# A change to a kernel

A Trainium2 kernel in raw Bass. Each change is traced through the code before it is run; then its result is given, and at the end why.

## The inputs

From the reference program:

~~~python
D_MODEL = 1024
BATCH = 1
SEQ = 256
DEPTH = 1
DEC_BATCH = 8
DEC_SEQ = 1
PAST_LEN = 1024
PAGE_SIZE = 128
N_HEADS = 16
N_KV_HEADS = 2
HEAD_DIM = 64
GROUP = N_HEADS // N_KV_HEADS
WINDOW = 128
ATTN_W = N_HEADS * HEAD_DIM
KV_W = N_KV_HEADS * HEAD_DIM
D_RNN = 1280
N_RNN_BLOCKS = 10
RNN_BLOCK = D_RNN // N_RNN_BLOCKS
CONV_W = 4
LRU_C = 8.0
N_EXPERTS = 32
TOP_K = 4
D_FF = 1024
SWIGLU_LIMIT = 7.0
SWIGLU_ALPHA = 1.702
MOE_BLOCK = 128
LN_EPS = 1e-5
DEEPNORM_ALPHA = (2 * DEPTH) ** 0.25
DEEPNORM_BETA = (8 * DEPTH) ** -0.25
PROJ_SPLITS = [ATTN_W, KV_W, KV_W, D_RNN, D_RNN, D_MODEL, D_MODEL]
PROJ_W = sum(PROJ_SPLITS)
kernel_name = "hybrid_swa_rglru_moe_deepnorm_step"
~~~

The reference program's inputs, by name, type and shape:

~~~text
x_prompt: float32 [1, 256, 1024]
x_sample: float32 [8, 1, 1024]
cache_k: float32 [1, 8, 128, 2, 64]
cache_v: float32 [1, 8, 128, 2, 64]
state_conv: float32 [1, 8, 3, 1280]
state_h: float32 [1, 8, 1280]
w_in: float32 [1, 1024, 5888]
attn_sinks: float32 [1, 16]
conv_w: float32 [1, 4, 1280]
conv_b: float32 [1, 1280]
rg_wa: float32 [1, 10, 128, 128]
rg_ba: float32 [1, 1280]
rg_wx: float32 [1, 10, 128, 128]
rg_bx: float32 [1, 1280]
rg_lambda: float32 [1, 1280]
w_attn_out: float32 [1, 1024, 1024]
w_rnn_out: float32 [1, 1280, 1024]
w_out: float32 [1, 1024, 1024]
ln1_g: float32 [1, 1024]
ln1_b: float32 [1, 1024]
w_router: float32 [1, 1024, 32]
b_router: float32 [1, 32]
w_up: float32 [1, 32, 1024, 2048]
b_up: float32 [1, 32, 2048]
w_down: float32 [1, 32, 1024, 1024]
b_down: float32 [1, 32, 1024]
ln2_g: float32 [1, 1024]
ln2_b: float32 [1, 1024]
~~~

## The kernel

This version passes the check below. Parts that the changes do not touch are left out, as marked.

~~~python
from collections import namedtuple
from contextlib import ExitStack
import numpy as np
import concourse.bass as bass
from concourse import mybir
F32 = mybir.dt.float32
F32R = mybir.dt.float32r
I32 = mybir.dt.int32
ALU = mybir.AluOpType
ACT = mybir.ActivationFunctionType
AX = mybir.AxisListType
P = 128
D = 1024
SEQ, DECB = 256, 8
T = SEQ + DECB
KD = D // P
TILES = [(0, 128), (128, 128), (256, 8)]
NH, NKV, HD = 16, 2, 64
# ... lines 19 to 21 left out
DR = 1280
RT = DR // P
CONV = 4
NE, TOPK, DFF = 32, 4, 1024
FT = 2 * DFF // P
LIMIT, SALPHA = 7.0, 1.702
ALPHA = 2.0 ** 0.25
EPS = 1e-5
PROJ = D + 2 * KVW + 2 * DR + 2 * D
CAP = 64
# ... lines 32 to 35 left out
NSTAT = 30
# ... lines 37 to 42 left out
SLOT = 2048
UPP = 4
PER = 6
NP = 10
XS = 64
LAST_PARTS = ((0, 2), (2, 3), (3, 4))
FIRST = ((0, 2), (2, 4), (4, 8))
C_ID, C_TRI = 0, 128
# ... lines 51 to 91 left out
    chunks, tiles = [], []
# ... lines 93 to 110 left out
    for n, (name, idx, _, _) in enumerate(tiles):
# ... lines 112 to 124 left out
def build(nc, a):
    chunks, tiles, order, NPC = plan()
# ... lines 127 to 133 left out
    with ExitStack() as whole:
        def sb(name, shape, dt=F32, scope=whole):
            return scope.enter_context(nc.sbuf_tensor(name, shape, dt))
        def sem(name):
            return whole.enter_context(nc.semaphore(name))
        pair = [whole.enter_context(nc.psum_tensor(f"pair{i}", [P, 2, 512], F32)) for i in range(4)]
        bank = [pair[i // 2][:, i % 2, :] for i in range(8)]
        GLU, LIN, GATH, TURN, ACTT, DOWN, SPOS, SGATE = bank
        const = sb("const", [P, C_KEEP])
        ident = const[:, C_ID:C_ID + P]
# ... lines 144 to 149 left out
        bx = sb("bx", [P, D])
# ... lines 151 to 162 left out
        sums = sb("sums", [P, 4])
# ... lines 164 to 227 left out
        xg = sb("xg", [P, 4, 2, CAP], scope=late)
        at = sb("at", [P, 4, 2, CAP], scope=late)
# ... lines 230 to 234 left out
        bsel = sb("bsel", [P, CAP], scope=late)
        gsb = sb("gsb", [P, 512], scope=late)
        sig = sb("sig", [P, 512], scope=late)
        lsb = sb("lsb", [P, 512], scope=late)
# ... lines 239 to 329 left out
        table_done = sem("table_done")
        table_ready = sem("table_ready")
        kv_stored = sem("kv_stored")
        bup_loaded = sem("bup_loaded")
        ln2_loaded = sem("ln2_loaded")
        half_used = sem("half_used")
        first_refill = sem("first_refill")
        last_part = [sem(f"last_part{i}") for i in range(len(LAST_PARTS))]
        v = sem("v")
        ring_loaded = [sem(f"ring_loaded{i}") for i in range(NP)]
        used_up = sem("used_up")
        onehot_ready = sem("onehot_ready")
        spread = sem("spread")
        gnew_ready = sem("gnew_ready")
        matched = sem("matched")
        bsel_ready = sem("bsel_ready")
        gathered = sem("gathered")
        gx_ready = sem("gx_ready")
        gx_turned = sem("gx_turned")
        xg_ready = sem("xg_ready")
        gt_ready = sem("gt_ready")
        presummed = sem("presummed")
        glu_done = sem("glu_done")
        glu_taken = sem("glu_taken")
        sig_ready = sem("sig_ready")
        gs_ready = sem("gs_ready")
        lin_taken = sem("lin_taken")
        act_ready = sem("act_ready")
        act_turned = sem("act_turned")
        at_ready = sem("at_ready")
        y_ready = sem("y_ready")
        combined = sem("combined")
        added = sem("added")
# ... lines 363 to 385 left out
        Blk = namedtuple("Blk", "first k last")
        LOOP_PAIR = NSTAT * PER
        def after(blk):
            return Blk(blk.first + 1, blk.k, False)
        def count(blk, per, extra):
            value = blk.first * per + extra
            return value if blk.k is None else blk.k * per + value
        def place(blk, i):
            if blk.last:
                q = LOOP_PAIR + PER + i
                rounds = blk.k + q // NP if q >= LOOP_PAIR + NP else q // NP + 1
            else:
                q = blk.first * PER + i
                rounds = q // NP + 1 if blk.k is None else blk.k + (q // NP + 1)
            return ring[q % NP], ring_loaded[q % NP], rounds * 16
# ... lines 401 to 404 left out
        EARLY = 5
        CH_ATT, CH_RNN = 24, 28
        X1_TO = ((4, 0), (5, 0), (4, 0), (5, 0), (1, 256))
        ORDER = (2, 0, 1)
        QUARTER = D // 4
        QUARTER_TO = (6, 2, 7, 1)
        RAW_TO = (0, 2, 0, 2)
# ... lines 412 to 418 stand in the diff
        def _(sp):
            wao = flat("w_attn_out").rearrange("(k p) n -> p k n", p=P)
            wro = flat("w_rnn_out").rearrange("(k p) n -> p k n", p=P)
            w_up = a["w_up"].rearrange("l e d n -> (l e d) n")
            w_down = a["w_down"].rearrange("l e d n -> (l e d) n")
            def used(c):
                if c < NPC:
# ... lines 426 to 432 left out
                else:
                    sp.wait_ge(x1_ready, 4)
            def expert_pair(blk, i, row0):
                dst, landed, _ = place(blk, i)
                if i < UPP:
                    src, k = w_up[bass.ds(row0 + i * 2 * P, 2 * P), :], 2
                else:
# ... lines 440 to 445 stand in the diff
                        w_down[bass.ds(row0 + (i - UPP) * 4 * P, 4 * P), :].rearrange("(p k) n -> p k n", p=P))
            for c, (kind, at0) in enumerate(chunks):
                if c >= RING:
                    used(c - RING)
                if kind == "win":
                    n0 = 0
                    if c == 0:
                        for i, ((k0, k1), done) in enumerate(zip(FIRST, first_part)):
                            sp.dma_start(slot(c)[:, k0 * 256:k1 * 256], a[f"w_first{i}"]).then_inc(done, 16)
# ... lines 455 to 468 left out
                for dst, src in pieces:
                    sp.dma_start(dst, src).then_inc(loaded[c % RING], 16)
                if c == 2:
                    sp.dma_start(ident, a["consts"][:, C_ID:C_ID + P]).then_inc(s_ident, 16)
# ... lines 473 to 476 left out
                if c == RING:
# ... lines 478 to 480 left out
                    sp.dma_start(bx[XS:XS + DECB, :], a["x_sample"][:, 0, :]).then_inc(s_x[2], 16)
                if c == RING + 1:
# ... lines 483 to 486 left out
                    for g in range(2):
                        sp.dma_start(bx[g * NE:(g + 1) * NE, :], flat("b_up")[:, g * DFF:(g + 1) * DFF]).then_inc(bup_loaded, 16)
                if c == CH_ATT:
# ... lines 490 to 493 left out
                    expert_pair(Blk(0, None, False), 0, 0)
                if CH_RNN <= c < CH_RNN + EARLY - 1:
                    sp.wait_ge(y_rnn_ready, 1)
                    sp.wait_ge(pack_ready, 1)
                    expert_pair(Blk(0, None, False), c - CH_RNN + 1, 0)
            sp.wait_ge(merged_ready, 8)
            sp.wait_ge(pack_stored, 16)
            for b in range(NSTAT):
                for i in range(PER):
                    q = b * PER + i
                    if q < EARLY:
                        continue
                    if q > NP:
                        sp.wait_ge(used_up, q - NP + 1)
# ... lines 508 to 511 left out
                    if q == 3 * PER:
# ... lines 513 to 516 left out
                    if q == NP:
                        dst, src = refill_parts(Blk(b, None, False), i, b * D)
                        sp.wait_ge(half_used, 1)
                        sp.dma_start(dst[:, 0:2, :], src[:, 0:2, :]).then_inc(first_refill, 16)
                        sp.wait_ge(used_up, 1)
                        sp.dma_start(dst[:, 2:4, :], src[:, 2:4, :]).then_inc(place(Blk(b, None, False), i)[1], 16)
                        continue
                    expert_pair(Blk(b, None, False), i, b * D)
# ... lines 525 to 527 left out
            with sp.Fori(0, n) as k:
                e = sp.value_load(tablei[0:1, bass.ds(column + k, 1)], min_val=0, max_val=NE - 1)
                row0 = e * D
                for i in range(PER):
                    sp.wait_ge(used_up, k * PER + ((NSTAT - 1) * PER + i + 1))
                    expert_pair(Blk(NSTAT, k, False), i, row0)
            for i in range(PER):
                q = LOOP_PAIR + PER + i
                if q < LOOP_PAIR + NP:
# ... lines 537 to 548 stand in the diff
            for q in range(4):
                c = slice(q * QUARTER, (q + 1) * QUARTER)
                for i, name in enumerate(("ln2_g", "ln2_b")):
                    sp.dma_start(ln2[32 * q:32 * q + 32, 2 * D + i * QUARTER:2 * D + (i + 1) * QUARTER],
                                 a[name][:, c].partition_broadcast(32)).then_inc(ln2_loaded, 16)
            for t in range(2):
                sp.wait_ge(fin_ready, t + 1)
                sp.dma_start(a["o_yp"][0, t * P:(t + 1) * P, :], tokens(t)).then_inc(y_out, 16)
            sp.wait_ge(fin_ready, 3)
            sp.dma_start(a["o_ys"], lsb[:, 0:QUARTER]).then_inc(y_out, 16)
            sp.wait_ge(y_out, 48)
        @block.gpsimd
        def _(pool):
# ... lines 562 to 577 left out
        def _(act):
            for i, (k0, k1) in enumerate(FIRST):
                act.dma_start(xT[:, k0:k1, :], a[f"xT{i}"]).then_inc(s_xT[i], 16)
            act.wait_ge(warm_ready, 1)
            act.activation(warm[:, :], warm[:, :], ACT.Copy)
            def turned_x(g, frm, col, ready, value, done):
                act.wait_ge(ready, value)
                if g < 4:
                    t, d0 = g // 2, 4 * (g % 2)
                    act.activation(xT[:, d0:d0 + 4, t * P:(t + 1) * P],
                                   bank[frm][:, :].rearrange("p (d n) -> p d n", d=4), ACT.Copy).then_inc(done, 1)
                else:
                    act.activation(xT[:, :, SEQ:T], bank[frm][:, col:col + 64].rearrange("p (d n) -> p d n", d=KD),
                                   ACT.Copy).then_inc(done, 1)
            def exps(n):
                act.wait_ge(max_ready, n + 2)
                for par_ in range(2):
                    h = 2 * n + par_
                    for blk, c in ((0, slice(0, 128)), (1, slice(128, 384))):
# ... lines 597 to 600 left out
            for what, n in order:
                if what == "tile":
                    name, idx, _, _ = tiles[n]
                    ps = bank[n % 4][:, 0:T]
                    act.wait_ge(tile_done, n + 1)
                    if name == "kv":
                        ins = act.activation((kT if idx == 0 else vT)[:, :], ps, ACT.Copy)
                    elif name == "q":
                        ins = act.activation(qT[:, idx, :], ps, ACT.Copy, scale=HD ** -0.5)
                    elif name == "xr":
                        act.activation(xrp[:, idx, 3:3 + SEQ], ps[:, 0:SEQ], ACT.Copy)
                        ins = act.activation(xrs[:, idx, :], ps[:, SEQ:T], ACT.Copy)
                    elif name in ("r", "i"):
# ... lines 614 to 616 left out
                        ins = act.activation((rg if name == "r" else ig)[:, idx, :], ps, ACT.Identity,
                                             bias=par[:, col:col + 1])
                    else:
                        ins = act.activation({"yr": yr, "ga": ga, "gb": gb}[name][:, idx, :], ps, ACT.Copy)
                    ins.then_inc(tile_evac, 1)
                elif what == "kvturn":
                    act.wait_ge(lam_in, 1)
                    act.activation(lamt[:, 2, :], lamt[:, 1, :], ACT.Exp, scale=-1.0).then_inc(lam_exp, 1)
# ... lines 625 to 627 left out
                    act.activation(v8[:, :], bank[7][0:DECB, 0:P], ACT.Copy).then_inc(kv_ready, 1)
# ... lines 629 to 645 left out
                elif what == "gate" and n == 0:
                    act.wait_ge(tile_evac, N_GATES)
                    act.activation(rg[:, :, :], rg[:, :, :], ACT.Sigmoid).then_inc(gates_done, 1)
# ... lines 649 to 653 left out
                    act.activation(ig[:, :, :], ig[:, :, :], ACT.Sigmoid).then_inc(gates_done, 1)
# ... lines 655 to 660 left out
                elif what == "gate":
                    act.wait_ge(ratio_ready, 1)
                    act.activation(sg[:, :, :], sg[:, :, :], ACT.Sqrt, scale=2.0).then_inc(root_done, 1)
# ... lines 664 to 667 left out
                elif what == "sample":
# ... lines 669 to 672 left out
                    elif n == 3:
                        act.wait_ge(s_pv, 1)
                        act.activation(o8, bank[5][:, 0:256].rearrange("p (i k) -> p i k", i=2), ACT.Copy).then_inc(s_oc, 1)
            act.wait_ge(tile_evac, NT1)
            act.activation(ga[:, :, :], ga[:, :, :], ACT.Sigmoid).then_inc(gates_done, 1)
            act.activation(gb[:, :, :], gb[:, :, :], ACT.Sigmoid).then_inc(gates_done, 1)
            def root(t, ready, value, done):
                r = rows_of(t)
                act.wait_ge(ready, value)
                act.activation(sd[r, t:t + 1], mv[r, t, 1:2], ACT.Sqrt, bias=epsc[r, :]).then_inc(done, 1)
# ... lines 683 to 690 left out
            for q in range(4):
                act.activation(small[:, q * QUARTER:(q + 1) * QUARTER], bank[1][32 * q:32 * q + DECB, 0:QUARTER], ACT.Copy)\
# ... lines 693 to 698 left out
            for q in range(4):
                act.wait_ge(raw_turned, q + 1)
                act.activation(xT[:, 2 * q:2 * q + 2, P:SEQ], bank[RAW_TO[q]][:, 0:256].rearrange("p (d n) -> p d n", d=2),
                               ACT.Copy).then_inc(raw_copied, 1)
# ... lines 703 to 705 left out
            def take_gather(blk):
                act.wait_ge(gathered, count(blk, 1, 1))
                act.activation(gx[:, :], GATH[:, :], ACT.Copy).then_inc(gx_ready, 1)
            def take_turned(blk):
                act.wait_ge(gx_turned, count(blk, 1, 1))
                act.activation(xg[:, :, :, :].rearrange("p j h n -> p (j h n)"), TURN[:, :], ACT.Copy)\
                    .then_inc(xg_ready, 1)
            def take_y(blk):
                act.wait_ge(used_up, count(blk, PER, PER))
                act.activation(ysb[:, :], DOWN[:, :], ACT.Copy).then_inc(y_ready, 1)
            def sigmoid(blk):
                act.wait_ge(glu_taken, count(blk, 1, 1))
                act.activation(sig[:, :], gsb[:, :], ACT.Sigmoid, scale=SALPHA).then_inc(sig_ready, 1)
            def take_act(blk):
                act.wait_ge(act_turned, count(blk, 1, 1))
                act.activation(at[:, :, :, :].rearrange("p j h n -> p (j h n)"), ACTT[:, :], ACT.Copy)\
                    .then_inc(at_ready, 1)
            def run(blk):
                sigmoid(blk)
                take_act(blk)
# ... lines 726 to 728 left out
            take_gather(Blk(0, None, False))
            turned_x1(2, 4)
            take_turned(Blk(0, None, False))
            turned_x1(3, 5)
            act.activation(warm[:, :], warm[:, :], ACT.Sigmoid)
            for b in range(NSTAT):
                run(Blk(b, None, False))
            act.wait_ge(table_ready, 1)
            n = loop_count(act)
# ... lines 738 to 746 stand in the diff
                                      bias=0.0 if bias is None else bias, accum_out=to)
            x1 = pair[FINAL[1]][:, :, :].rearrange("p a n -> p (a n)")
            act.wait_ge(final_done, 2)
            moved_sum(x1, tokens(1), negm2[:, 0:1], -1.0 / D, None).then_inc(own_sum, 1)
            root(0, var2_ready, 1, sd2_ready)
            act.wait_ge(own_sum, 1)
            moved_sum(x1, tokens(1), sums[:, 1:2], 1.0, negm2[:, 0:1]).then_inc(own_sum, 1)
            act.wait_ge(final_done, 3)
            moved_sum(QUARTERS, gsb[:, 0:QUARTER], sums[:, 2:3], -1.0 / D, None).then_inc(part_summed, 1)
            act.wait_ge(own_sum, 2)
            act.activation(sd[:, 1:2], sums[:, 1:2], ACT.Sqrt, scale=1.0 / D, bias=epsc[:, :]).then_inc(sd2_ready, 1)
            act.wait_ge(all_summed, 1)
            act.activation(negm2[:, 1:2], LIN[:, 0:1], ACT.Copy).then_inc(own_sum, 1)
            act.wait_ge(own_sum, 3)
            act.wait_ge(part_summed, 1)
            moved_sum(QUARTERS, gsb[:, 0:QUARTER], sums[:, 3:4], 1.0, negm2[:, 1:2]).then_inc(part_summed, 1)
            act.wait_ge(all_summed, 2)
            act.activation(sd[:, 2:3], LIN[:, 8:9], ACT.Sqrt, scale=1.0 / D, bias=epsc[:, :]).then_inc(sd2_ready, 1)
        @block.tensor
        def _(pe):
            def stay_busy(n):
                for _ in range(n):
                    pe.matmul(bank[7][:, 0:P], ones[:, :], ones[:, :], start=True, stop=True)
            def turn_x(g, to, col, done):
                if g < 4:
                    t, d0 = g // 2, 4 * (g % 2)
                    for j in range(4):
                        last = pe.transpose(bank[to][:, j * P:(j + 1) * P], xtok[:, t, (d0 + j) * P:(d0 + j + 1) * P],
                                            ident)
                else:
                    r = rows_of(2)
                    for d in range(KD):
                        last = pe.transpose(bank[to][:, col + d * 8:col + d * 8 + 8], bx[r, d * P:(d + 1) * P], ident[r, r])
                last.then_inc(done, 1)
            pe.wait_ge(ones_ready, 1)
            stay_busy(8)
            def scores(n):
# ... lines 784 to 787 left out
                for q0, c0, width in ((0, 0, 128), (P, 128, 256)):
                    for par_ in range(2):
                        r = slice(par_ * 64, par_ * 64 + 64)
# ... lines 791 to 793 left out
            def weigh(n):
# ... lines 795 to 797 left out
                for to, blk, part, first, last in ((6, 0, 0, True, True), (7, 0, 1, True, False), (7, 1, 2, False, True)):
                    for par_ in range(2):
                        ins = pe.matmul(bank[to][par_ * 64:par_ * 64 + 64, 384:512], vtok[:, blk, g * HD:(g + 1) * HD],
                                        pT[:, par_, part * P:(part + 1) * P], start=first, stop=last)
                ins.then_inc(pv_done, 1)
# ... lines 803 to 821 left out
            for what, n in order:
# ... lines 823 to 841 left out
                elif what == "kvturn":
# ... lines 843 to 846 left out
                    pe.transpose(bank[7][0:DECB, 0:P], vT[:, SEQ:T], ident).then_inc(kv_turned, 1)
# ... lines 848 to 886 left out
            for m in range(16):
# ... lines 888 to 891 left out
                if m < 8:
                    c, half = CH_AO + m // 2, m % 2
                    w, src, kk = slot(c).rearrange("p (k n) -> p k n", k=KD), oT, KD
                else:
                    c, half = CH_RO + m - 8, 0
                    w, src, kk = slot(c)[:, 0:DR].rearrange("p (k n) -> p k n", k=RT), yr, RT
# ... lines 898 to 1018 left out
            def gather_tile(t, first, last):
                for h in range(2):
                    ins = pe.matmul(GATH[h * CAP:(h + 1) * CAP, :], onehot[:, t, :], xtok[:, t, h * 512:(h + 1) * 512],
                                    start=first, stop=last)
                return ins
            def gather(blk):
                pe.wait_ge(onehot_ready, count(blk, 1, 1))
                gather_tile(0, True, False)
                gather_tile(1, False, False)
            def row_group(g, to, first, last):
                r = slice(32 * g, 32 * g + 32)
                for h in range(2):
                    ins = pe.matmul(to[h * CAP:(h + 1) * CAP, :], bsel[r, :], bx[r, h * 512:(h + 1) * 512],
                                    start=first, stop=last)
                return ins
            def biases_and_samples():
                row_group(0, GLU, True, False)
                row_group(1, LIN, True, False)
                row_group(2, GATH, False, True).then_inc(gathered, 1)
            def routes():
                r = slice(96, 128)
                for c, to in ((0, SPOS), (512, SGATE)):
                    for h in range(2):
                        last = pe.matmul(to[h * CAP:(h + 1) * CAP, 0:T], bsel[r, :], bx[r, c:c + T], start=True, stop=True)
# ... lines 1043 to 1046 left out
            def turn_gathered(blk):
                pe.wait_ge(gx_ready, count(blk, 1, 1))
                for j in range(4):
                    first = (j // 2) * 2 * P + j % 2
                    last = pe.transpose(TURN[:, j * P:(j + 1) * P], gx[:, first:first + 2 * P - 1:2], ident)
                last.then_inc(gx_turned, 1)
            def landed(blk, i):
                _, s, value = place(blk, i)
                pe.wait_ge(s, value)
            def up_rows(blk, i, row, to, first_col):
                w, _, _ = place(blk, i)
                for h in range(2):
                    c = row * 2 * DFF + first_col + h * 512
                    last = pe.matmul(to[h * CAP:(h + 1) * CAP, :], xg[:, 2 * (i % 2) + row, i // 2, :], w[:, c:c + 512],
                                     start=False, stop=i == UPP - 1 and row == 1)
                return last
            def up(blk, i):
                landed(blk, i)
                for row in range(2):
                    up_rows(blk, i, row, GLU, 0)
                    last = up_rows(blk, i, row, LIN, DFF)
                    if blk.first == 0 and i == 0 and row == 0:
                        last.then_inc(half_used, 1)
                last.then_inc(used_up, 1)
            def up_end(blk):
                landed(blk, 2)
                up_rows(blk, 2, 0, GLU, 0)
                up_rows(blk, 2, 1, GLU, 0)
                up_rows(blk, 2, 0, LIN, DFF)
                landed(blk, 3)
                up_rows(blk, 3, 0, GLU, 0)
                up_rows(blk, 3, 1, GLU, 0).then_inc(glu_done, 1)
                up_rows(blk, 2, 1, LIN, DFF).then_inc(used_up, 1)
                up_rows(blk, 3, 0, LIN, DFF)
                up_rows(blk, 3, 1, LIN, DFF).then_inc(used_up, 1)
            def turn_act(blk):
                pe.wait_ge(act_ready, count(blk, 1, 1))
                for j in range(4):
                    last = pe.transpose(ACTT[:, j * P:(j + 1) * P], lsb[:, j:4 * P:4], ident)
# ... lines 1086 to 1099 stand in the diff
                                         start=i == UPP and kk == 0, stop=i == PER - 1 and kk == 3)
                last.then_inc(used_up, 1)
            def combine(blk, with_biases=False):
                pe.wait_ge(y_ready, count(blk, 1, 0))
                pe.wait_ge(gt_ready, count(blk, 1, 0))
                pe.wait_ge(gnew_ready, count(blk, 1, 1))
                if with_biases:
                    pe.wait_ge(biases_loaded, 32)
                def biases(j):
                    for h in range(2):
                        r = slice(h * NE, (h + 1) * NE)
# ... lines 1111 to 1115 left out
                for j in range(4):
                    if j == 3:
                        pe.wait_ge(added, count(blk, 4, -3))
                        if with_biases:
                            biases(3)
                    for h in range(2):
                        last = pe.matmul(pair[ADD_PAIR[j]][:, h, 0:T], ysb[h * CAP:(h + 1) * CAP, j * P:(j + 1) * P],
                                         gt[h * CAP:(h + 1) * CAP, :], start=not with_biases, stop=True)
                    last.then_inc(combined, 1)
            def run(blk, step=None, stepped=None):
                pe.wait_ge(xg_ready, count(blk, 1, 1))
                up(blk, 0)
# ... lines 1128 to 1131 left out
                up(blk, 1)
# ... lines 1133 to 1138 left out
                up_end(blk)
                if blk.first > 0:
                    pe.wait_ge(added, count(blk, 4, 0))
                gather(after(blk))
                pe.wait_ge(bsel_ready, count(blk, 1, 2))
                pe.wait_ge(lin_taken, count(blk, 1, 1))
                turn_act(blk)
# ... lines 1146 to 1149 left out
                pe.wait_ge(at_ready, count(blk, 1, 1))
                down(blk, UPP)
                turn_gathered(after(blk))
                down(blk, UPP + 1)
            begin = Blk(0, None, False)
# ... lines 1155 to 1161 left out
            row_group(0, GLU, True, False)
            row_group(1, LIN, True, False)
# ... lines 1164 to 1170 left out
            run(Blk(1, None, False), count_tokens, over_ready)
            run(Blk(2, None, False), place_extra, extra_ready)
            run(Blk(3, None, False), extra_table, table_ready)
            for b in range(4, NSTAT):
                run(Blk(b, None, False))
            n = loop_count(pe)
            with pe.Fori(0, n) as k:
                run(Blk(NSTAT, k, False))
            def presum(t):
                t0, _ = TILES[t]
                for h in range(2):
                    for j in range(4):
                        pe.matmul(pair[FINAL[t]][:, h, j * P:(j + 1) * P], yT[:, j, h, t0:t0 + P], ident,
                                  start=j == 0, stop=False)
            def presum_quarters():
                for k in range(2):
                    for q in range(4):
                        pe.matmul(QUARTERS[32 * q:32 * q + 32, k * P:(k + 1) * P], xT[:, 2 * q + k, T - 32:T], ident,
                                  start=k == 0, stop=False)
            def last_block(t):
                t0, _ = TILES[t]
                for h in range(2):
                    last = pe.matmul(pair[FINAL[t]][:, h, :], gt[h * CAP:(h + 1) * CAP, t0:t0 + P],
                                     ysb[h * CAP:(h + 1) * CAP, :], start=False, stop=True)
                last.then_inc(final_done, 1)
            def last_quarters():
                for q in (0, 2, 1, 3):
                    r, c = slice(q // 2 * CAP, q // 2 * CAP + CAP), q % 2 * QUARTER
                    last = pe.matmul(QUARTERS[32 * q:32 * q + 32, :], gt[r, T - 32:T], ysb[r, c:c + QUARTER],
# ... lines 1200 to 1219 stand in the diff
            last_block(1)
            last_quarters()
            pe.wait_ge(across_ready, 1)
            for i in range(2):
                pe.wait_ge(part_summed, i + 1)
                pe.matmul(LIN[:, 8 * i:8 * i + 1], across, sums[:, 2 + i:3 + i], start=True, stop=True)\
                    .then_inc(all_summed, 1)
        @block.vector
        def _(dve):
            steps = [0]
            def link(ins):
                steps[0] += 1
                ins.then_inc(v, 1)
# ... lines 1233 to 1235 left out
            dve.memset(bx[XS:XS + 32, :], 0.0).then_inc(x_cleared, 1)
# ... lines 1237 to 1268 left out
            SEGS = ((0, slice(0, 128)), (1, slice(128, 384)))
            def maxima(n):
# ... lines 1271 to 1280 left out
                h = slice(2 * n, 2 * n + 2)
# ... lines 1282 to 1294 left out
            def conv(n):
# ... lines 1296 to 1302 left out
                for j in range(1, CONV):
                    dve.scalar_tensor_tensor(out=o, in0=xrp[:, n, j:j + SEQ], scalar=w(j), in1=o,
                                             op0=ALU.mult, op1=ALU.add)
                    src = stat[:, n, j:24:3] if j < 3 else xrs[:, n, :]
                    ins = dve.scalar_tensor_tensor(out=os_, in0=src, scalar=w(j), in1=os_, op0=ALU.mult, op1=ALU.add)
                    if j < CONV - 1:
                        link(ins)
                    else:
                        ins.then_inc(conv_ready, 1)
            def recurrence():
                dve.wait_ge(s_bd, 32)
                for i, (to, by) in enumerate(((wc, gain_f), (wb, offset_f))):
                    link(dve.tensor_tensor(to, wr[:, :, :], by.unsqueeze(2).broadcast_to([P, KD, NE]), ALU.mult))
                    ins = dve.tensor_reduce(wsum[:, i * NE:(i + 1) * NE], to.rearrange("p k e -> p e k"), AX.X, ALU.add)
                ins.then_inc(wsum_ready, 1)
# ... lines 1318 to 1336 left out
            for what, n in order:
# ... lines 1338 to 1343 left out
                elif what == "sample" and n == 0:
# ... lines 1345 to 1348 left out
                    for g in range(2):
                        for q in range(2):
                            src = qT[q * 64:q * 64 + 64, 4 * g:4 * g + 4, SEQ:T].rearrange("p f b -> p b f")
# ... lines 1352 to 1370 left out
                elif what == "sample" and n == 4:
                    dve.wait_ge(s_ot, 1)
                    ps = bank[4][:, 0:256].rearrange("p (b h) -> p b h", b=DECB)
                    for g in range(2):
                        for q in range(2):
                            dst = oT[q * 64:q * 64 + 64, 4 * g:4 * g + 4, SEQ:T].rearrange("p f b -> p b f")
# ... lines 1377 to 1405 left out
            def normalise(t, value, parts):
# ... lines 1407 to 1411 left out
                for part in range(parts):
                    c = slice(part * w, (part + 1) * w)
                    ins = dve.scalar_tensor_tensor(out=x[:, c], in0=x[:, c], scalar=mv[r, t, 0:1], in1=gains[r, c],
# ... lines 1415 to 1491 left out
            def select_rows(column):
                dve.tensor_scalar(bsel[:, :], key, posc[:, bass.ds(column, 1)], None, ALU.is_equal).then_inc(bsel_ready, 1)
# ... lines 1494 to 1523 left out
            softmax(rows_of(2), slice(2, 3), 3).then_inc(gates_ready, 1)
            softmax(slice(0, P), slice(0, 2), 3).then_inc(gates_ready, 1)
# ... lines 1526 to 1528 left out
            def next_rows(blk, column):
                dve.wait_ge(gathered, count(blk, 1, 1))
                one_hot(column)
                dve.wait_ge(spread, count(blk, 1, 1))
                select_rows(column)
            def take_routes(blk, column):
                dve.wait_ge(spread, count(blk, 1, 1))
                dve.wait_ge(gt_ready, count(blk, 1, 0))
                dve.tensor_scalar(gnew[:, :], SPOS[:, 0:T], slotc[:, bass.ds(column, 1)], None,
                                  ALU.is_equal).then_inc(matched, 1)
                dve.wait_ge(matched, count(blk, 1, 1))
                dve.tensor_tensor(gnew[:, :], gnew[:, :], SGATE[:, 0:T], ALU.mult).then_inc(gnew_ready, 1)
            def adds(blk):
                for j in range(4):
                    dve.wait_ge(combined, count(blk, 4, j - 3))
                    y, more = yT[:, j, :, :], pair[ADD_PAIR[j]][:, :, 0:T]
                    if blk.first == 1:
                        ins = dve.scalar_tensor_tensor(out=y, in0=y, scalar=ALPHA, in1=more, op0=ALU.mult, op1=ALU.add)
                    else:
                        ins = dve.tensor_tensor(y, y, more, ALU.add)
                    ins.then_inc(added, 1)
            def copy_gates(blk):
                dve.wait_ge(gnew_ready, count(blk, 1, 1))
                dve.tensor_copy(gt[:, :], gnew[:, :]).then_inc(gt_ready, 1)
            def activate(blk):
                dve.wait_ge(glu_done, count(blk, 1, 1))
                dve.tensor_scalar(gsb[:, :], GLU[:, :], LIMIT, None, ALU.min).then_inc(glu_taken, 1)
                dve.wait_ge(sig_ready, count(blk, 1, 1))
                dve.wait_ge(glu_taken, count(blk, 1, 1))
                dve.tensor_tensor(gsb[:, :], gsb[:, :], sig[:, :], ALU.mult).then_inc(gs_ready, 1)
                dve.wait_ge(used_up, count(blk, PER, UPP))
                dve.tensor_scalar(lsb[:, :], LIN[:, :], LIMIT, -LIMIT, ALU.min, ALU.max).then_inc(lin_taken, 1)
                dve.wait_ge(lin_taken, count(blk, 1, 1))
                dve.wait_ge(gs_ready, count(blk, 1, 1))
                dve.scalar_tensor_tensor(out=lsb[:, :], in0=lsb[:, :], scalar=1.0, in1=gsb[:, :],
                                         op0=ALU.add, op1=ALU.mult).then_inc(act_ready, 1)
            def run(blk, column, step=None):
# ... lines 1566 to 1570 left out
                activate(blk)
                take_routes(after(blk), column)
            begin = Blk(0, None, False)
            dve.wait_ge(routes_turned, 1)
            dve.tensor_copy(bx[96:128, 0:T], ACTT[0:NE, 0:T]).then_inc(routes_copied, 1)
            dve.tensor_copy(bx[96:128, 512:512 + T], DOWN[0:NE, 0:T]).then_inc(routes_copied, 1)
            dve.tensor_copy(posmT, ACTT[0:NE, 0:T]).then_inc(routes_copied, 1)
            for h in range(2):
                dve.tensor_copy(gateT[h * NE:(h + 1) * NE, :], DOWN[0:NE, 0:T]).then_inc(routes_copied, 1)
# ... lines 1580 to 1585 left out
            activate(begin)
            take_routes(after(begin), 1)
            def over_tokens():
                dve.wait_ge(count_done, 1)
                tokens_in = GATH[0:NE, 0:1]
                link(dve.tensor_scalar(ov[:, 2:3], tokens_in, float(CAP), None, ALU.is_gt))
                for j in range(2, 5):
                    link(dve.scalar_tensor_tensor(out=ov[:, j + 1:j + 2], in0=tokens_in, scalar=float(j * CAP),
                                                  in1=ov[:, j:j + 1], op0=ALU.is_gt, op1=ALU.add))
                dve.tensor_tensor(ov[:, 1:2], ov[:, 5:6], const[0:NE, C_FIRST:C_FIRST + 1], ALU.add).then_inc(over_ready, 1)
            def place_over():
# ... lines 1597 to 1608 left out
                link(dve.tensor_scalar(shift, shift, -float(CAP), -float(CAP), ALU.mult, ALU.add))
                dve.tensor_tensor(shift, shift, ohw[:, 1, :], ALU.mult).then_inc(extra_ready, 1)
            def take_table():
                dve.wait_ge(table_done, 1)
                for t in range(3):
                    link(dve.tensor_copy(columns(t)[:, NSTAT:C_LAST], GATH[rows_of(t), t * NLOOP:(t + 1) * NLOOP]))
                for r in (slice(0, XS), slice(96, P)):
                    link(dve.tensor_copy(posc[r, NSTAT:C_LAST], TURN[r, 0:NLOOP]))
                link(dve.tensor_tensor(slotc[:, NSTAT:C_LAST], slotc[:, NSTAT:C_LAST], TURN[:, 32:32 + NLOOP], ALU.subtract))
                dve.tensor_copy(tablei[0:1, 0:NLOOP], TURN[0:1, 0:NLOOP]).then_inc(table_ready, 1)
            run(Blk(1, None, False), 2, over_tokens)
            run(Blk(2, None, False), 3, place_over)
            run(Blk(3, None, False), 4, take_table)
            for b in range(4, NSTAT - 1):
                run(Blk(b, None, False), b + 1)
            dve.wait_ge(table_ready, 1)
            n = loop_count(dve)
            column = loop_column(dve)
            run(Blk(NSTAT - 1, None, False), column + NSTAT)
            with dve.Fori(0, n) as k:
                run(Blk(NSTAT, k, False), k + (column + (NSTAT + 1)))
# ... lines 1630 to 1637 stand in the diff
            for q in range(1, 4):
                last = dve.tensor_copy(across[:, 32 * q:32 * q + 32], across[:, 0:32])
            last.then_inc(across_ready, 1)
            flat = lambda t: pair[FINAL[t]][:, :, :].rearrange("p a n -> p (a n)")
            def centred(out, x, less_mean, op, gains):
                return dve.scalar_tensor_tensor(out=out, in0=x, scalar=less_mean, in1=gains, op0=op, op1=ALU.mult)
            def scaled(t, out, offsets):
                dve.wait_ge(sd2_ready, t + 1)
# ... lines 1646 to 1660 left out
            link(centred(lsb[:, 0:QUARTER], QUARTERS, negm2[:, 1:2], ALU.add, ln2[:, 2 * D:2 * D + QUARTER]))
            scaled(2, lsb[:, 0:QUARTER], ln2[:, 2 * D + QUARTER:2 * D + 2 * QUARTER])
INS = ["x_prompt", "x_sample", "cache_k", "cache_v", "state_conv", "attn_sinks", "rg_wa", "rg_wx", "w_attn_out", "w_rnn_out", "ln1_g", "ln1_b",
       "w_router", "b_router", "w_up", "b_up", "w_down", "b_down", "ln2_g", "ln2_b"]
# ... lines 1665 to 1667 left out
def layouts(x):
    by_feature = lambda rows: np.reshape(rows, (-1, RT, P)).transpose(2, 1, 0)
    tokens = np.concatenate([x["x_prompt"][0], x["x_sample"][:, 0]])
    vectors = np.concatenate([np.reshape(x[n][0], (-1, P)) for n in ("conv_w", "conv_b", "rg_ba", "rg_bx", "rg_lambda")])
    states = np.concatenate([np.reshape(x["state_conv"][0], (-1, DR)), x["state_h"][0]])
    sinks = np.zeros((P, 1), np.float32)
    for h in range(NH):
        sinks[h::32, 0] = x["attn_sinks"][0, h]
    turned = tokens.T.reshape(KD, P, T).transpose(1, 0, 2)
    w_tiled = x["w_in"][0].reshape(KD, P, PROJ // 256, 256).transpose(2, 1, 0, 3)
    pieces = {}
# ... lines 1679 to 1685 stand in the diff
            "small": np.concatenate([vectors.T, by_feature(states).reshape(P, RT * 32), sinks,
                                     x["ln1_g"][0].reshape(KD, P).T, x["ln1_b"][0].reshape(KD, P).T], 1),
            "consts": constants()}
def kernel(**inputs):
    import concourse.bacc as bacc
    from concourse.bass_utils import run_bass_kernel_spmd
    nc = bacc.Bacc("TRN2", target_bir_lowering=False, num_devices=1)
# ... lines 1693 to 1702 left out
    out = {name: r.results[0]["out_" + name] for name, _ in OUTS}
    kT = out["o_kT"].reshape(P, P + DECB)
    pack = out["o_pack"].reshape(P, RT, 20).transpose(2, 1, 0).reshape(20, DR)
    ks, cs = out["o_ks"].copy(), out["o_cs"].copy()
    ks[0, :, WIN - 1] = kT[:, P:].T.reshape(DECB, NKV, HD)
    cs[0, :, CONV - 2] = pack[4:12]
    ys = out["o_ys"].reshape(4, 32, D // 4)[:, 32 - DECB:].transpose(1, 0, 2).reshape(DECB, 1, D)
    return (out["o_yp"], ys, kT[:, 0:P].T.reshape(1, 1, WIN, NKV, HD), out["o_vp"],
            pack[0:3].reshape(1, 1, CONV - 1, DR), pack[3:4].reshape(1, 1, DR), ks, out["o_vs"], cs,
            pack[12:20].reshape(1, DECB, DR))
~~~

## The check

Each version is built for the chip and then run in the instruction-level simulator with its race detector on. The run must end, and the outputs must be finite and agree with the reference within bounds. A version can fail by a data race, a semaphore race, a deadlock, NaN or inf, wrong values, a read of memory that it has not written, or a refusal by the build. The simulator fills memory that was never written with NaN and refuses most reads of bytes that still belong to an earlier tile.

## Change 1, to the kernel above

~~~diff
--- before.py
+++ after.py
@@ -412,7 +412,9 @@
         small = gb[XS:XS + DECB, :, :].rearrange("p a b -> p (a b)")[:, 0:D]
         ADD_PAIR = (2, 1, 3, 2)
         FINAL = (1, 3)
-        QUARTERS = GLU[:, 0:D // 4]
+        QUARTERS = GLU[:, 2 * P:2 * P + D // 4]
+        half_cols = lambda f: slice(f * QUARTER, (f + 1) * QUARTER)
+        glu_lin = lambda f: ((GLU[:, 0:QUARTER], LIN[:, 0:QUARTER]), (ACTT[:, 0:QUARTER], ACTT[:, QUARTER:2 * QUARTER]))[f]
         across = gnew[:, 0:P]
         block = whole.enter_context(nc.Block())
         @block.sync
@@ -440,6 +442,13 @@
                     src, k = w_down[bass.ds(row0 + (i - UPP) * 4 * P, 4 * P), :], 4
                 sp.dma_start(dst.rearrange("p (k n) -> p k n", k=k),
                              src.rearrange("(p k) n -> p k n", p=P)).then_inc(landed, 16)
+            def last_pair(blk, i):
+                dst, landed, _ = place(blk, i)
+                if i < PER - 1:
+                    sp.dma_start(dst, a["up_last"][i] if i < UPP else a["down_last"][i - UPP]).then_inc(landed, 16)
+                    return
+                for (k0, k1), done in zip(LAST_PARTS, last_part):
+                    sp.dma_start(dst[:, k0 * D:k1 * D], a["down_last"][i - UPP][:, k0 * D:k1 * D]).then_inc(done, 16)
             def refill_parts(blk, i, row0):
                 dst, _, _ = place(blk, i)
                 return (dst.rearrange("p (k n) -> p k n", k=4),
@@ -537,12 +546,7 @@
                     sp.wait_ge(used_up, q - NP + 1)
                 else:
                     sp.wait_ge(used_up, n * PER + ((NSTAT - 1) * PER + q - LOOP_PAIR - NP + 1))
-                if i == PER - 1:
-                    dst, src = refill_parts(Blk(NSTAT, n, True), i, (NE - 1) * D)
-                    for (k0, k1), done in zip(LAST_PARTS, last_part):
-                        sp.dma_start(dst[:, k0:k1, :], src[:, k0:k1, :]).then_inc(done, 16)
-                else:
-                    expert_pair(Blk(NSTAT, n, True), i, (NE - 1) * D)
+                last_pair(Blk(NSTAT, n, True), i)
             sp.wait_ge(used_up, n * PER + ((NSTAT - 1) * PER + LN2_PAIR + 1))
             sp.dma_start(ln2[:, 0:D], a["ln2_g"].partition_broadcast(P)).then_inc(ln2_loaded, 16)
             sp.dma_start(ln2[:, D:2 * D], a["ln2_b"].partition_broadcast(P)).then_inc(ln2_loaded, 16)
@@ -738,9 +742,18 @@
             with act.Fori(0, n) as k:
                 run(Blk(NSTAT, k, False))
             end = Blk(NSTAT, n, True)
-            sigmoid(end)
+            def half_sigmoid(f):
+                act.wait_ge(glu_taken, count(end, 1, 1 + f))
+                act.activation(sig[:, half_cols(f)], gsb[:, half_cols(f)], ACT.Sigmoid, scale=SALPHA).then_inc(sig_ready, 1)
+            def take_half_act(f):
+                act.wait_ge(act_turned, count(end, 1, 1 + f))
+                act.activation(at[:, 2 * f:2 * f + 2, :, :].rearrange("p j h n -> p (j h n)"), bank[f][:, 0:2 * P], ACT.Copy)\
+                    .then_inc(at_ready, 1)
+            half_sigmoid(0)
+            take_half_act(0)
+            half_sigmoid(1)
             act.activation(warm[:, :], warm[:, :], ACT.Sqrt)
-            take_act(end)
+            take_half_act(1)
             take_y(end)
             def moved_sum(src, out, to, scale, bias):
                 return act.activation(out, src, ACT.Identity if bias is None else ACT.Square, scale=scale,
@@ -1086,14 +1099,10 @@
                 last.then_inc(act_turned, 1)
             def down(blk, i):
                 w, _, _ = place(blk, i)
-                final = blk.last and i == PER - 1
-                if not final:
-                    landed(blk, i)
+                landed(blk, i)
                 if blk.first == 1 and i == NP - PER:
                     pe.wait_ge(first_refill, 16)
                 for kk in range(4):
-                    if final and kk in [k0 for k0, _ in LAST_PARTS]:
-                        pe.wait_ge(last_part[[k0 for k0, _ in LAST_PARTS].index(kk)], 16)
                     for h in range(2):
                         last = pe.matmul(DOWN[h * CAP:(h + 1) * CAP, :], at[:, kk, i - UPP, :],
                                          w[:, kk * D + h * 512:kk * D + (h + 1) * 512],
@@ -1200,20 +1209,64 @@
                                      start=False, stop=True)
                 last.then_inc(final_done, 1)
             end = Blk(NSTAT, n, True)
+            def half_up(u, groups):
+                w, _, _ = place(end, u)
+                for g in groups:
+                    to = glu_lin(u // 2)[g]
+                    for r in range(4):
+                        i, row = 2 * (u % 2) + r // 2, r % 2
+                        for h in range(2):
+                            c = (r * 2 + g) * 512 + h * QUARTER
+                            last = pe.matmul(to[h * CAP:(h + 1) * CAP, :], xg[:, 2 * (i % 2) + row, i // 2, :],
+                                             w[:, c:c + QUARTER], start=False, stop=u % 2 == 1 and r == 3 and (u == 1 or g == 1))
+                return last
+            def half_biases():
+                for g in range(2):
+                    r = slice(32 * g, 32 * g + 32)
+                    for h in range(2):
+                        pe.matmul(glu_lin(1)[g][h * CAP:(h + 1) * CAP, :], bsel[r, :],
+                                  bx[r, h * 512 + QUARTER:(h + 1) * 512], start=g == 0, stop=False)
+            def half_turn(f):
+                pe.wait_ge(act_ready, count(end, 1, 1 + f))
+                c = half_cols(f)
+                for j in range(2):
+                    last = pe.transpose(bank[f][:, j * P:(j + 1) * P], lsb[:, c.start + j:c.stop:2], ident)
+                last.then_inc(act_turned, 1)
+            def half_down(f):
+                w, _, _ = place(end, UPP + f)
+                if f == 0:
+                    landed(end, UPP)
+                pe.wait_ge(at_ready, count(end, 1, 1 + f))
+                starts = [k0 for k0, _ in LAST_PARTS]
+                for k in range(4):
+                    if f == 1 and k in starts:
+                        pe.wait_ge(last_part[starts.index(k)], 16)
+                    for h in range(2):
+                        last = pe.matmul(DOWN[h * CAP:(h + 1) * CAP, :], at[:, 2 * f + k % 2, k // 2, :],
+                                         w[:, k * D + h * 512:k * D + (h + 1) * 512],
+                                         start=f == 0 and k == 0, stop=f == 1 and k == 3)
+                last.then_inc(used_up, 1)
             pe.wait_ge(xg_ready, count(end, 1, 1))
-            up(end, 0)
+            landed(end, 0)
+            half_up(0, (0, 1)).then_inc(used_up, 1)
             combine(end)
-            up(end, 1)
+            landed(end, 1)
+            half_up(1, (0,)).then_inc(glu_done, 1)
+            half_up(1, (1,)).then_inc(used_up, 1)
             pe.wait_ge(added, count(end, 4, 0))
+            half_biases()
             presum(0)
-            up_end(end)
-            pe.wait_ge(glu_taken, count(end, 1, 1))
+            landed(end, 2)
+            half_up(2, (0, 1)).then_inc(used_up, 1)
+            half_turn(0)
             presum(1)
+            pe.wait_ge(at_ready, count(end, 1, 1))
             presum_quarters()
-            turn_act(end)
-            pe.wait_ge(at_ready, count(end, 1, 1))
-            down(end, UPP)
-            down(end, UPP + 1)
+            landed(end, 3)
+            half_up(3, (0, 1)).then_inc(used_up, 1)
+            half_down(0)
+            half_turn(1)
+            half_down(1)
             pe.wait_ge(y_ready, count(end, 1, 1))
             pe.wait_ge(gt_ready, count(end, 1, 1))
             last_block(0)
@@ -1630,8 +1683,26 @@
             end = Blk(NSTAT, n, True)
             adds(end)
             copy_gates(end)
-            activate(end)
-            dve.wait_ge(act_ready, count(end, 1, 1))
+            def half_activate(f):
+                c = half_cols(f)
+                glu, lin = glu_lin(f)
+                if f == 0:
+                    dve.wait_ge(glu_done, count(end, 1, 1))
+                else:
+                    dve.wait_ge(used_up, count(end, PER, UPP))
+                dve.tensor_scalar(gsb[:, c], glu, LIMIT, None, ALU.min).then_inc(glu_taken, 1)
+                dve.wait_ge(sig_ready, count(end, 1, 1 + f))
+                dve.wait_ge(glu_taken, count(end, 1, 1 + f))
+                dve.tensor_tensor(gsb[:, c], gsb[:, c], sig[:, c], ALU.mult).then_inc(gs_ready, 1)
+                dve.wait_ge(used_up, count(end, PER, 2 + 2 * f))
+                dve.tensor_scalar(lsb[:, c], lin, LIMIT, -LIMIT, ALU.min, ALU.max).then_inc(lin_taken, 1)
+                dve.wait_ge(lin_taken, count(end, 1, 1 + f))
+                dve.wait_ge(gs_ready, count(end, 1, 1 + f))
+                dve.scalar_tensor_tensor(out=lsb[:, c], in0=lsb[:, c], scalar=1.0, in1=gsb[:, c],
+                                         op0=ALU.add, op1=ALU.mult).then_inc(act_ready, 1)
+            half_activate(0)
+            half_activate(1)
+            dve.wait_ge(act_ready, count(end, 1, 2))
             link(dve.tensor_tensor(across[:, 0:32], ident[:, 0:32], ident[:, 32:64], ALU.add))
             link(dve.tensor_tensor(across[:, 0:32], across[:, 0:32], ident[:, 64:96], ALU.add))
             link(dve.tensor_tensor(across[:, 0:32], across[:, 0:32], ident[:, 96:128], ALU.add))
@@ -1679,7 +1750,11 @@
     for i, (k0, k1) in enumerate(FIRST):
         pieces[f"xT{i}"] = turned[:, k0:k1]
         pieces[f"w_first{i}"] = w_tiled[D // 256, :, k0:k1].reshape(P, -1)
+    up = x["w_up"][0, NE - 1].reshape(2, 2, P, 2, 2, 2, 2, D // 4)
+    down = x["w_down"][0, NE - 1].reshape(2, 2, P, 2, D)
     return {**pieces,
+            "up_last": up.transpose(6, 0, 2, 1, 3, 4, 5, 7).reshape(4, P, 2 * SLOT),
+            "down_last": down.transpose(1, 2, 0, 3, 4).reshape(2, P, 2 * SLOT),
             "kcT": x["cache_k"][0].reshape(DECB, WIN, KVW).transpose(2, 0, 1),
             "w_tiled": w_tiled.reshape(-1, P, KD * 256),
             "w_out_tiled": x["w_out"][0].reshape(KD, P, 4, 256).transpose(2, 1, 0, 3).reshape(4, P, KD * 256),
~~~

### Trace

1. The hunks, in order.
   - `QUARTERS` moves to GLU columns 256:512 (bank 0). `half_cols` and `glu_lin` are new: half 0 uses GLU and LIN columns 0:256, half 1 uses ACTT 0:256 and 256:512.
   - SP gains `last_pair`, which reads new DRAM inputs `up_last` and `down_last` into ring slots and signals `landed` or `last_part`.
   - The SP tail calls `last_pair` for all six pairs.
   - ACT splits the sigmoid and the at copy into halves (gsb, sig, at, banks 0 and 1; `glu_taken`, `sig_ready`, `act_turned`, `at_ready`).
   - `down` loses its last-block branch.
   - PE gains `half_up`, `half_biases`, `half_turn`, `half_down` and a new order.
   - DVE gains `half_activate`, and its final wait becomes `act_ready` 2.
   - `layouts` builds the two inputs.

2. Do the host layouts match the device indices? The up matrix is [1024, 2048], reshaped to (a0, a1, p, k, g, h, f, c), so row = (2·a0+a1)·256 + 2p + k and column = g·1024 + h·512 + f·256 + c. `transpose(6, 0, 2, 1, 3, 4, 5, 7)` gives (f, a0, p, a1, k, g, h, c), reshaped to [4, 128, 4096]. `half_up` reads `c = (r * 2 + g) * 512 + h * QUARTER`, with r = 2·a1 + k and u = 2f + a0. For u=3, r=3, g=1, h=1 the start is 7·512+256 = 3840 and the end 4096, the slot's end. Its stationary operand has i = 2·1+1 = 3, row 1: `xg[:, 3, 1, :]`, as `up_rows(blk, 3, 1, ...)` uses. The indices agree.

3. Do the down rows match the turned activations? `half_turn` takes `lsb[:, c.start + j:c.stop:2]`: 128 columns, column 256f + 2p + j. On row block h this is feature 512h + 256f + 2p + j. `take_half_act` stores it in `at[:, 2f+j, h, :]`. The down reshape gives row 512h + 256f + 2p + j, and the transpose gives (f, p, h, j, D). `half_down` pairs `at[:, 2 * f + k % 2, k // 2, :]` with column block k = 2h + j. For f=1, k=3: at index 3, h=1, columns 3072:4096. This agrees too.

4. Who writes the weights before the first read? `last_pair` fills the same `place` slot and increments the same `landed` by 16, for i = 0..4; i=5 splits into three `last_part` increments, over columns 0:2048, 2048:3072, 3072:4096. PE calls `landed` for 0, 1, 2, 3 and UPP, then waits on `last_part` at k = 0, 2, 3 in half 1. The SP waits before refilling are kept. Declaration of the new DRAM tensors lies in lines left out (1693 to 1702); other layout keys, such as `w_first0`, are reached through `a` in the same way.

5. Do the counters add up? For the last block with n loops, `used_up` starts at 180+6n. `half_up(0)`, `half_up(1, (1,))`, `half_up(2)`, `half_up(3)`, `half_down(0)`, `half_down(1)` add six in all. DVE waits for +2 (LIN half 0) and +4 (both parts of half 1); `take_y` waits for +6. `glu_done` rises once. `glu_taken`, `sig_ready`, `gs_ready`, `lin_taken`, `act_ready`, `act_turned`, `at_ready` rise twice, with waits at +1 and +2. No block follows that would expect only one increment.

6. Can the chain stall? PE finishes `half_up(1)`, so DVE takes GLU, ACT applies the sigmoid, and DVE raises `act_ready` to +1 with `used_up` +2. PE reaches `half_turn(0)`, ACT copies, and `at_ready` +1 releases `presum_quarters` and then `half_up(3)`. `used_up` +4 starts DVE's second half, and ACT is by then at `half_sigmoid(1)`. PE meanwhile does `half_down(0)`, needing `at_ready` +1, then waits for `act_ready` +2 in `half_turn(1)`. ACT's next copy gives +2 for `half_down(1)`. The earlier `adds(end)` on DVE needs only `combine(end)`, which PE issues before `half_up(1)`. No cycle appears.

7. Does a bank meet two engines? GLU: DVE reads it after `glu_done`. PE writes LIN, ACTT and pair 1 next, and returns to GLU in `half_turn(0)` after `act_ready` +1, which follows that read. ACT then reads GLU 0:256 while PE may run `presum(1)` on banks 6 and 7. `pe.wait_ge(at_ready, count(end, 1, 1))` holds `presum_quarters` off bank 0 until that read ends. LIN is read by DVE before `act_ready` +1, then untouched until `half_turn(1)`. ACTT is written by `half_biases` after `added` reaches 4·30+4n, so all the last adds have read pair 2. DVE reads ACTT only after `used_up` +4, when PE's remaining work uses DOWN and LIN.

8. Do the written bits survive? In ACTT, `half_biases` uses `start=g == 0`. The g=0 matmuls clear the full bank for quadrants 0-1 and then 2-3; the g=1 matmuls find clear bits at columns 256:512 and overwrite. The Trainium skill's PSUM page states exactly this: the clear covers the bank, and a matmul without it overwrites where the bit is clear. All `half_up(2)` and `half_up(3)` matmuls then add.
   - GLU holds full-width biases from `row_group(0, GLU, True, False)`; half 0 adds onto columns 0:256 only. The transpose later overwrites 0:256, after the half-0 sums were taken.
   - `presum_quarters` starts on k=0 in all four quadrants, so stale biases at 256:512 are dropped, and k=1 overwrites its columns. Nothing else writes bank 0 before `last_quarters` adds.
   - DOWN is started by f=0, k=0 for both h; all later matmuls add, through `half_turn(1)`, which touches only LIN.

9. Are the half-1 biases right? bx columns h·512+256 to (h+1)·512 against GLU rows h are features 512h+256 onward, matching f=1. `bsel` is rewritten only by `select_rows`, and no `next_rows` is called for the last block, so the last expert's selection still stands. No printed line overwrites bx rows 0:64 after their load; the late reuse of bx cannot be settled beyond the printed lines.

10. Are SBUF halves ordered? DVE's second half writes gsb and lsb columns 256:512, and PE turns lsb 0:256 in `half_turn(0)`: disjoint. `take_half_act(1)` writes at[:, 2:4] after `half_turn(1)`, which follows `half_down(0)`. The Trainium skill's TensorE page says matmuls complete in program order. Same-engine DVE reads follow `glu_taken`, `gs_ready` and `lin_taken` waits. `across` still follows the wait for `act_ready`, now at +2, after `copy_gates(end)` consumed gnew.

11. Are the operands legal? DVE takes one PSUM input per instruction, ACT copies fp32, every matmul output is at most 512 columns in one bank, and row starts are 0 or 64. Final users of `QUARTERS` read 256 columns in place, and the LIN sums come after ACT's LIN read, through `part_summed`.

12. Forecast: no fault is found. The riskiest access is `presum_quarters` writing GLU beside ACT's read of the turned half; the `at_ready` wait before it closes that. What remains uncertain is the unprinted tensor declarations and any hidden reuse of bx. The version is expected to pass.

Verdict before the run: it passes the check (chance of passing: 86 in 100).

### Result

The version failed with a data race.

~~~text
PsumBankConflict: PSUM bank conflict (core 0): PE WRITE(pair2) and the earlier PE WRITE(pair2) both use PSUM bank 4, partitions 0-31, and nothing orders them: the earlier instruction is PE instruction #3331 and engine PE is only synchronized with PE instructions through #3314. PSUM collision: two Tensor Engine matmuls from different row tiles (stationary operands at SBUF partitions 0 and 32, tiling mode 32x64) write the same PSUM bank quadrant (partitions 0-63 and 0-63) without ordering. The PE array runs different row tiles of one tiling mode concurrently; on trn2 this is NRT error 1004 (PSUM_COLLISION) at 4 or more fp32 columns per matmul and silently wrong sums at 1-2 columns.
Prior Instruction I-5581 :  PE Matmult wait:S[added]>=R[PE_tmp_5578] out=[dt.float32@pair2_set:[[1024, 64], [1, 256]]] in=[dt.float32@bx_set+256:[[1024, 32], [1, 256]], dt.float32@bsel_set:[[64, 32], [1, 64]]] start_tensor_calc=True stop_tensor_calc=False tile_size=(32, 64) tile_position=(0, 0) 
Current Instruction I-5583 :  PE Matmult out=[dt.float32@pair2_set+256:[[1024, 64], [1, 256]]] in=[dt.float32@bx_set+33024:[[1024, 32], [1, 256]], dt.float32@bsel_set+2048:[[64, 32], [1, 64]]] start_tensor_calc=False stop_tensor_calc=False tile_size=(32, 64) tile_position=(32, 0) 
~~~

## Trying a fix

The message names two TensorE writes to bank 4, which is ACTT: I-5581 reads `bsel` and `bx` at partition 0, I-5583 at partition 32. These are the g=0 and g=1 matmuls of `half_biases` for h=0, both on partitions 0-63. The change set this off by giving `glu_lin(1)` two halves of one bank; `row_group(0, GLU, ...)` and `row_group(1, LIN, ...)` use two banks. Disjoint columns do not help: row tiles of one mode run concurrently. Order is known only through #3314; counting back over the 16 matmuls of `half_up(1, ...)`, that is `combine`'s last, reached through `added`. A repair must make g=1 wait for both g=0 matmuls to complete. A semaphore does this and keeps the bank layout, the biases and the clear by g=0. No other printed place shows this slip.

~~~diff
--- before.py
+++ after.py
@@ -334,4 +334,5 @@
         ln2_loaded = sem("ln2_loaded")
         half_used = sem("half_used")
+        half_started = sem("half_started")
         first_refill = sem("first_refill")
         last_part = [sem(f"last_part{i}") for i in range(len(LAST_PARTS))]
@@ -1224,7 +1225,11 @@
                 for g in range(2):
                     r = slice(32 * g, 32 * g + 32)
+                    if g == 1:
+                        pe.wait_ge(half_started, 1)
                     for h in range(2):
-                        pe.matmul(glu_lin(1)[g][h * CAP:(h + 1) * CAP, :], bsel[r, :],
-                                  bx[r, h * 512 + QUARTER:(h + 1) * 512], start=g == 0, stop=False)
+                        last = pe.matmul(glu_lin(1)[g][h * CAP:(h + 1) * CAP, :], bsel[r, :],
+                                         bx[r, h * 512 + QUARTER:(h + 1) * 512], start=g == 0, stop=False)
+                    if g == 0:
+                        last.then_inc(half_started, 1)
             def half_turn(f):
                 pe.wait_ge(act_ready, count(end, 1, 1 + f))
~~~

The increment sits on g=0's h=1 matmul, and matmuls complete in order, so the wait covers both row blocks before either g=1 matmul. The new semaphore has one increment and one wait, and the increment is issued first, so no deadlock follows. The clear still precedes the g=1 overwrite. Remaining risks are the left-out semaphore total and a later fault hidden by this one; `half_up(2)` reaches ACTT in another tiling mode, so it should not meet the same refusal. Chance of passing: 85 in 100.

The patched version passed the check.

The run confirms that ordering g=1 after g=0 in `half_biases` removes the conflict and the check reports no second fault; the patched version was not run on a chip. The patch cures the fault. It gives up any overlap of the two groups, and g=1's h=0 matmul also waits for g=0's h=1 matmul, which writes other quadrants. The try's "must" was too strong: a wait of each g=1 matmul for the g=0 matmul of its own h, or two separate banks, would also keep the writes apart. The rest of the change is kept, and no other printed place needs mending.

## Why change 1 failed

The Trainium skill's PSUM page gives the rule: two TensorE writes from different row tiles of one tiling mode into one bank × quadrant must be synchronised by software. A chip is harmed too: the page measures error 1004 at four or more columns, and these have 256. Before the change, `row_group(0, GLU, True, False)` and `row_group(1, LIN, True, False)` were protected by writing different banks.

The trace in hindsight. Step 8 stopped short. Its account of the bits holds once the two groups are ordered, but it quoted `start=g == 0`, noted that g=0 and g=1 share ACTT, and tested only the written bits. Step 7 asked "Does a bank meet two engines?" and so never asked whether PE meets itself. Its last sentence is also false as written: after `used_up` +4 PE still writes pairs 1 and 3 in `last_block` and bank 0 in `last_quarters`, though not ACTT. Step 11's "row starts are 0 or 64" was false: `half_biases` reads `bsel` and `bx` from partitions 0 and 32, and `presum_quarters` writes from row 32 * q. The unstated assumption was that PE's program order keeps its writes apart.

Step 9's column and feature match holds. Step 10 holds for the 128-row transposes and matmuls that it discusses; the completion in program order that it cites does not prevent overlapping writes between row tiles. Step 12 was false: a fault was there to find, and the access that it called riskiest, `presum_quarters`, was not the one that failed and is unchanged in the patched version.

To carry over. When matmuls from different row tiles of one tiling mode (stationary operands at different start partitions) write one PSUM bank, check that a wait on the earlier one's completion, direct or through another engine, or an explicit drain orders them wherever their output quadrants coincide; disjoint columns and queue order do not suffice.
